# A change to a kernel

A Trainium2 kernel in raw Bass. Each change is traced through the code before it is run; then its result is given, and at the end why.

## The inputs

From the reference program:

~~~python
D_MODEL = 1024
BATCH = 1
SEQ = 256
DEPTH = 1
CHUNK = 64
Q_BLOCK = 128
HEAD_DIM = 64
D_MIX = D_MODEL
SB_HEADS = 8
SB_WIDTH = SB_HEADS * HEAD_DIM
RW_WIDTH = D_MIX - SB_WIDTH
RW_HEADS = RW_WIDTH // HEAD_DIM
DECAY_LORA = 64
AAA_LORA = 64
GATE_LORA = 128
RW_PROJ = 3 * RW_WIDTH + DECAY_LORA + AAA_LORA + GATE_LORA
PROJ_WIDTH = 3 * SB_WIDTH + RW_PROJ
D_FF = 2816
FFN_HALF = 0.5
RMS_EPS = 1e-6
LNX_EPS = 64e-5
GRID_W = 64
CTX_LEN = 256
EPS = 1e-6
N_HEADS = 8
HEAD_DIM_2 = D_MODEL // 16
QK_W = N_HEADS * 2 * HEAD_DIM_2
V_W = N_HEADS * 2 * HEAD_DIM_2
ATTN_SCALE = HEAD_DIM_2 ** -0.5
ROT_FREQS = HEAD_DIM_2 // 4
ROPE_BASE = 10000.0
LAMBDA_STD = 0.1
F_GROUPS = 4
F_GROUP_DIM = D_MODEL // 8
F_W = F_GROUPS * F_GROUP_DIM
Q_OFF = 0
K_OFF = Q_OFF + QK_W
V_OFF = K_OFF + QK_W
F_OFF = V_OFF + V_W
GA_OFF = F_OFF + F_W
GF_OFF = GA_OFF + D_MODEL
PROJ_W = GF_OFF + D_MODEL
N_GROUPS = 4
EXPERTS_PER_GROUP = 4
N_EXPERTS = N_GROUPS * EXPERTS_PER_GROUP
def setup_inputs(seed=0):
    out = dict(first_inputs(seed))
    for name, value in second_inputs(seed + 1).items():
        if name != "x":
            out[name + "_2"] = value
    return out
def setup_inputs(seed=0):
    import zlib
    import numpy as np
    out = dict(_drawn_inputs(seed))
    spreads = {}
    factors = {'sb_q_norm': 3.624,
     'sb_k_norm': 3.914,
     'rw_w2': 5.597,
     'rw_a0': 3.681,
     'rw_k_k': 4.615,
     'rw_k_a': 3.308,
     'rw_ln_w': 3.91,
     'rw_ln_b': 8.0,
     'norm_ffn2': 3.319,
     'b_mod_2': 3.524,
     'norm1_g_2': 8.0,
     'norm2_g_2': 6.545,
     'lam_q1_2': 64.0,
     'lam_k1_2': 64.0,
     'lam_q2_2': 5.192,
     'lam_k2_2': 4.702,
     'subln_g_2': 8.0,
     'b_router_group_2': 8.0,
     'b_router_expert_2': 8.0,
     'final_g_2': 8.106}
    for name, (base, spread) in spreads.items():
        noise = np.random.default_rng([zlib.crc32(name.encode()), seed]).standard_normal(out[name].shape)
        drawn = base * np.exp(spread * noise) if base else spread * noise
        out[name] = __import__('jax').numpy.asarray(drawn.astype(out[name].dtype))
    for name, factor in factors.items():
        out[name] = (out[name] * factor).astype(out[name].dtype)
    return out
~~~

## The kernel

This version passes the check below. Parts that the changes do not touch are left out, as marked.

~~~python
from contextlib import ExitStack
import numpy as np
import concourse.bass as bass
from concourse import mybir
P = 128
F32 = mybir.dt.float32
F32R = mybir.dt.float32r
U32 = mybir.dt.uint32
ACT = mybir.ActivationFunctionType
ALU = mybir.AluOpType
AX_X = mybir.AxisListType.X
T = 256
TT = T // P
# ... lines 14 to 35 left out
for _n, _w in (("ident", 128), ("eps", 2), ("ones", 128), ("dft_d", 256), ("dft_n", 1024), ("iota", 64), ("rev", 16), ("fold", 32), ("half", 2), ("neg_half", 2),
# ... lines 37 to 39 left out
def constant_table():
# ... lines 41 to 45 left out
    put("ident", np.eye(P))
# ... lines 47 to 76 left out
    put("iota", np.tile(np.arange(64), (P, 1)))
# ... lines 78 to 116 left out
def build(nc, a, out):
    ctx = ExitStack()
    with ctx:
        shared = {
# ... lines 121 to 140 left out
                         ("logits_kept_a", 1), ("final_a", 1)],
            "dve_once": [("first_lo", 2), ("mu_rest", 1), ("q_gain", 1), ("ctx_lo", 1), ("n4_lo", 1),
                         ("logits_kept_v", 1), ("picked_0", 1), ("rounds", 1),
                         ("gain_kept", 2), ("n6_gained", 3), ("n6_inv", 2)],
# ... lines 145 to 151 stand in the diff
                                  ("scaled", 2, ("n1", "n2", "n3", "ctx", "n4", "n5")),
                                  ("turned", 4, ("n1", "n2", "n3", "ctx", "n4", "n5")),
                                  ("cols_a", 4, ("ctx", "n4", "n5")),
                                  ("cols_v", 4, ("ctx", "n4", "n5")),
# ... lines 156 to 158 left out
            in_parts = {("ss", "n2"): 4, ("ss", "n3"): 4, ("ss", "n4"): 4,
                        ("scaled", "n1"): 3, ("scaled", "n2"): 3, ("scaled", "n3"): 3, ("scaled", "n4"): 3,
                        ("turned", "n1"): 7, ("turned", "n2"): 7, ("turned", "n3"): 7}
            shared["each_" + what] = [(f"{tag}_{what}", in_parts.get((what, tag), count)) for tag in tags]
        sems, base = {}, {}
        for group, events in shared.items():
            count = 0
            for name, n in events:
                base[name] = (group, count)
                count += n
        def S(name):
            group = base.get(name, (name, 0))[0]
            if group not in sems:
                sems[group] = ctx.enter_context(nc.semaphore(group))
            return sems[group]
        def W(name, n):
            before = base.get(name, (name, 0))[1]
            return S(name), n + before if before else n
        def sb(name, shape):
            return ctx.enter_context(nc.sbuf_tensor(name, shape, F32))
        def with_r(name, shape):
            whole = sb(name, shape)
            offset = nc.sbuf_base - 4 * int(np.prod(shape[1:]))
            return whole, nc.alloc_sbuf_tensor_at(name + "_r", shape, F32R, offset=offset)
        ring, ring_r = with_r("ring", [P, RING * SLOT])
        cst, cst_r = with_r("cst", [P, N_CONST])
        vec = sb("vec", [P, N_VEC])
        x = sb("x", [P, TT, D])
        hall, hall_r = with_r("hall", [P, 2, KT, T])
        gb, gb_r = with_r("gb", [P, 2, D])
        arena, arena_r = with_r("arena", [P, 27 * 1024])
# ... lines 190 to 195 stand in the diff
            return cst[:, at:at + n]
        def V(name, i=0):
            at, _ = VEC_AT[name]
            return vec[:, at + i:at + i + 1]
        def A(blk, n=1024, off=0):
            return arena[:, blk * 1024 + off:blk * 1024 + off + n]
        def AR(blk, n=1024, off=0):
            return arena_r[:, blk * 1024 + off:blk * 1024 + off + n]
        def tiles(blk, k=4, n=T, off=0):
            return A(blk, k * n, off).rearrange("p (k n) -> p k n", k=k)
        ident, ones, head_mean = C("ident"), C("ones"), C("head_mean")
# ... lines 207 to 236 left out
        def hi(n):
# ... lines 238 to 243 left out
            return AR(blocks[n % HI_RING], SLOT)
# ... lines 245 to 248 left out
        def win_hi(j):
            block = (23, 21, 17, 25, None, 23, 25, None, 4, 25, 7, None, 5)[j]
            whole = gb_r[:, :, :].rearrange("p g n -> p (g n)") if block is None else AR(block, SLOT)
# ... lines 252 to 297 left out
        hid, hid_lo, hid_hi = (m.rearrange("p (b f n) -> p b f n", b=2, f=2) for m in (A(20), AR(20), AR(12)))
# ... lines 299 to 340 left out
        both_hi, both_lo = (AR(j, 4096).rearrange("p (c k n) -> p c k n", c=2, k=KT) for j in (23, 2))
# ... lines 342 to 355 left out
        four_hi, four_lo = (AR(j).rearrange("p (k n) -> p k n", k=4) for j in (13, 14))
        heads_hi, y_mix_hi, y_mix_lo = (AR(j, 2048).rearrange("p (k n) -> p k n", k=8) for j in (23, 2, 4))
# ... lines 358 to 367 left out
        logit = cst[:, past + 1884:past + 1948].rearrange("p (t n) -> p t n", t=TT)
        x4_t = hall[:, 1]
        h_sel = A(0, 2048).rearrange("p (k u n) -> p k u n", k=KT, u=2)
        hs, hs_t = A(5, 512), A(5, 512, 512).rearrange("p (k n) -> p k n", k=4)
        def by_twos(m, order):
# ... lines 373 to 384 stand in the diff
                     (13, 32), (14, 32), (15, 8), (16, 32), (17, 2), (18, 2), (19, 32), (20, 32), (21, 32), (22, 1),
# ... lines 386 to 391 stand in the diff
            return ps[:, b0:b0 + 2, :].rearrange("p b (f n) -> p (b f) n", f=2)
        gate_row = nc.dram_tensor("gate_row", (1, 2, D), F32, kind="Internal").ap()
        early = CONSTS["ident"][1] + CONSTS["eps"][1]
        block = ctx.enter_context(nc.Block())
        w_four = a["w_four_out_2"].rearrange("(k p) n -> p k n", p=P)
# ... lines 397 to 403 left out
        def _(sp):
# ... lines 405 to 409 left out
            def c256(name, c):
                return w_cols[name][:, :, bass.ds(c * 256, 256)]
            def r256(name, c):
                return w_rows[name][:, bass.ds(c * 2, 2), :]
# ... lines 414 to 438 left out
            for j, c in enumerate([6 + c for c in RW_ORDER] + list(range(6))):
# ... lines 440 to 447 left out
            for j, c in enumerate(W2_ORDER):
# ... lines 449 to 459 left out
            def load_expert(m, four, u=0):
                w, c = (w_gu[m // 4], m % 4 // 2) if m < 8 else (w_dn, m % 4 // 2)
                src = w.rearrange("(q i) c p k n -> q i c p k n", i=4)[bass.ds(four, 1), 2 * u + m % 2, c, :, :, :].squeeze(0)
                parts = exp_slot(m, u)
                n = src.shape[1] // len(parts)
                for j, part in enumerate(parts):
# ... lines 466 to 536 left out
        def _(pool):
# ... lines 538 to 550 left out
            for m in (inv_t, inv_tt):
                pool.tensor_copy(m, C("eye_st").unsqueeze(1).broadcast_to([P, 16, CH])).then_inc(S("inv_init"), 1)
            for level in range(6):
                if level == 1:
                    pool.wait_ge(*W("gram_k", 4))
                for t in range(TT):
# ... lines 557 to 560 left out
                    pool.tensor_tensor(level_a[level % 2][:, s8, :], ab_t[:, s8, :],
                                       C("levels")[:, level * CH:(level + 1) * CH].unsqueeze(1).broadcast_to(
# ... lines 563 to 574 left out
        def _(pe):
# ... lines 576 to 579 left out
            def mm(out_, lhsT, rhs, start=True, stop=True, group=False):
                return pe.matmul(out_, lhsT, rhs, start=start, stop=stop, skip_group_check=group)
# ... lines 582 to 1077 left out
            for t in (1, 0):
# ... lines 1079 to 1081 left out
                for g in range(4):
                    m = mm(ps[:, 2 * t + g // 2, (g % 2) * T:(g % 2 + 1) * T], f_t[:, g, t * P:(t + 1) * P],
                           C("dft_d"))
                    if g % 2:
                        m.then_inc(S("dft_1"), 1)
            def turn_heads(j):
                pe.wait_ge(*W("heads_scaled", j + 1))
                for h in range(2 * j, 2 * j + 2):
                    for t in range(TT):
                        m = pe.transpose(ps[:, 4 + j, (h % 2) * T + t * P:(h % 2) * T + (t + 1) * P],
                                         heads[:, t, h, :], ident)
# ... lines 1093 to 1097 left out
            dft_n = C("dft_n").rearrange("p (t c n) -> p t c n", t=TT, c=2)
# ... lines 1099 to 1107 left out
            for c in range(2):
                split_weight(N_FO + c)
                w = [z.rearrange("p (k n) -> p k n", k=4) for z in (hi(N_FO + c), lo(N_FO + c))]
                by_pair = ((0, (0, 1)), (0, (2, 3)), (1, (0, 1, 2, 3)))
                for half_, ks in by_pair:
                    pe.wait_ge(*W("four_lo", 1 if c == 0 and ks == (0, 1) else 2))
                    for m_ in (2 * half_, 2 * half_ + 1):
                        for k in ks:
                            m = mm3(ps[:, 2 * c + half_, (m_ % 2) * T:(m_ % 2 + 1) * T],
                                    [z[:, k, m_ * P:(m_ + 1) * P] for z in w], [four_hi[:, k, :], four_lo[:, k, :]],
                                    start=k == 0 and m_ % 2 == 0, stop=k == 3, group=True)
# ... lines 1119 to 1130 left out
            for c in range(4):
# ... lines 1132 to 1134 left out
                for f, t in [(f, t) for t in range(TT) for f in range(2)] if c == 3 else [
                        (f, t) for f in range(2) for t in range(TT)]:
                    for h in range(2):
                        m = mm3(ps[:, 2 * t + h, :],
                                [y[:, 2 * c + f, t * P:(t + 1) * P] for y in (y_mix_hi, y_mix_lo)],
                                [w[:, f, h * 512:(h + 1) * 512] for w in (hi_rows(n), lo_rows(n))],
                                start=c == 0 and f == 0, stop=c == 3 and f == 1, group=True)
# ... lines 1142 to 1146 left out
            for t in range(TT):
                for c in range(2):
# ... lines 1149 to 1152 left out
                    for k in range(4):
                        m = pe.transpose(ps[:, 4 + 2 * t + c, k * P:(k + 1) * P], quarter[:, k, :], ident)
                    m.then_inc(S("n5_turned"), 1)
            pe.wait_ge(*W("route_w", 1))
            for t in range(TT):
                pe.wait_ge(*(W("n5_cols_v", 2) if t else W("n5_cols_a", 2)))
                for c in range(2):
                    for g in range(4):
                        m = mm(ps[32 * g:32 * g + 32, 2 * t, 0:P], w_gain[:, 4 * c + g, :],
                               x4_t[:, 4 * c + g, t * P:(t + 1) * P], start=c == 0, stop=c == 1, group=True)
                m.then_inc(S("logits_t"), 1)
            for t in range(TT):
                pe.wait_ge(*(W("logits_kept_v", 1) if t else W("logits_kept_a", 1)))
                m = mm(ps[:, 1, 32 * t:32 * t + 20], logits_t[:, t * P:(t + 1) * P], C("fold")[:, 0:20])
            m.then_inc(S("logits"), 1)
            pe.wait_ge(*W("x4_done", 4))
            for t in range(TT):
                for h in range(2):
                    m = mm(ps[:, 4 + 2 * t + h, :], ident, x[:, t, h * 512:(h + 1) * 512], stop=False, group=True)
            m.then_inc(S("gathered"), 1)
            pe.wait_ge(*W("chosen", 1))
            before = C("causal")[:, 0:P]
            sel = rt(4).rearrange("p (t e) -> p t e", t=TT)
            mm(ps[:, 1, 0:32], before, rt(4), stop=False)
# ... lines 1177 to 1179 left out
            def scatter(n, h, sem=None):
                for t in range(TT):
                    for j, y in enumerate((y_hi, y_lo)):
                        if t == 0:
                            pe.wait_ge(*W(("y_hi", "y_lo")[j], n(h + 1, 2)))
                        m = mm(ps[:, 4 + 2 * t + h, :], pick_t[:, t, :], y[:, h, :], start=False, stop=False,
                               group=True)
# ... lines 1187 to 1192 left out
            def gather_two(ks):
                for k in ks:
                    for t in range(TT):
                        for z in (xn_hi, xn_lo):
                            m = mm(ps[:, 2 + k // 2 % 2, (k % 2) * T:(k % 2 + 1) * T], z[:, t, k * P:(k + 1) * P],
                                   pick[:, t].rearrange("p u n -> p (u n)"), start=t == 0 and z is xn_hi,
                                   stop=t == 1 and z is xn_lo)
# ... lines 1200 to 1203 left out
            for k in range(KT):
                if k == 4:
                    pe.wait_ge(*W("rounds", 1))
                for t in range(TT):
                    m = mm(ps[:, (2, 3, 0, 1)[k // 2], (k % 2) * P:(k % 2 + 1) * P], xn[:, t, k * P:(k + 1) * P],
                           pick_0[:, t, :], start=t == 0, stop=t == 1)
# ... lines 1210 to 1212 left out
            def turn(pair, u):
                n = lambda a, per=1: nth(a, pair, u, per)
                for w in range(2):
                    for c in range(2):
# ... lines 1217 to 1222 left out
                        for k in range(4):
                            for e in range(2):
                                m = mm(ps[e * SLOTS:(e + 1) * SLOTS, w, :],
                                       h_sel[:, 4 * c + k, 1 - u, e * SLOTS:(e + 1) * SLOTS], two[e][k],
                                       start=c == 0 and k == 0, stop=c == 1 and k == 3, group=True)
# ... lines 1228 to 1230 left out
                if u == 0:
                    pe.wait_ge(*W("picked", pair + 1))
                    pe.wait_ge(*W("xn_lo", 1))
                    gather_two(range(4))
                else:
                    pe.wait_ge(*W("pick_t", n(1)))
# ... lines 1237 to 1239 left out
                for k in range(4):
                    m = pe.transpose(ps[:, 0, k * P:(k + 1) * P], hs[:, k * P:(k + 1) * P], ident)
                m.then_inc(S("hs_turned"), 1)
                if u == 0:
                    pe.wait_ge(*W("pick_t", n(1)))
                    scatter(n, 0)
                    pe.wait_ge(*W("h_sel_v", pair * 4 + 6))
                    pe.wait_ge(*W("h_sel_a", pair * 4 + 6))
# ... lines 1248 to 1258 stand in the diff
                    pe.wait_ge(*W("h_sel_v", pair * 4 + 8))
                    pe.wait_ge(*W("h_sel_a", pair * 4 + 8))
                for c in range(2):
                    two = [exp_rows(8 + 2 * c + e, u) for e in range(2)]
                    for e in range(2):
                        expert_weight(8 + 2 * c + e, pair, u)
                    for f, h in (((0, 0), (0, 1), (1, 0), (1, 1)), ((0, 0), (1, 0), (0, 1), (1, 1)))[c]:
                        for e in range(2):
                            m = mm(ps[e * SLOTS:(e + 1) * SLOTS, 2 + h, :],
                                   hs_t[:, 2 * c + f, e * SLOTS:(e + 1) * SLOTS],
                                   two[e][f][:, h * 512:(h + 1) * 512], start=c == 0 and f == 0,
                                   stop=c == 1 and f == 1, group=True)
# ... lines 1271 to 1274 left out
                pe.wait_ge(*W("pick_t", n(2)))
# ... lines 1276 to 1280 left out
            for h in range(2):
                if h == 0:
                    pe.wait_ge(*W("pick_t", n_r * (E // 2) + 1))
                scatter(lambda a, per: n_r * (E // 2 * per) + a, h, "moe_sum")
        @block.scalar
        def _(act):
            def f(out_, in_, func, **kw):
                return act.activation(out_, in_, func, **kw)
# ... lines 1289 to 1317 left out
            def norm_cols_hi(tag, gain, ks=range(KT)):
                for k in ks:
                    act.wait_ge(*W(tag + "_turned", min(k + 1, KT - 1)))
                    f(h_hi[:, k, :], turned_at(k), ACT.Copy, scale=gain(k)).then_inc(S(tag + "_hi"), 1)
            def split(n, it=None, per=0):
# ... lines 1323 to 1333 left out
                f(hi(n), slot(n), ACT.Copy).then_inc(S("w_hi"), 1)
# ... lines 1335 to 1339 left out
            for g in range(2):
                act.wait_ge(*(W(f"w_in_slot{N_FFN1 % RING}", 16) if g else W("first_in", 16)))
                f(hi_cols(N_FFN1)[:, 4 * g:4 * g + 4, :], cols(N_FFN1)[:, 4 * g:4 * g + 4, :], ACT.Copy).then_inc(
# ... lines 1343 to 1367 left out
            def high_in(j):
                n = N_WIN + j
                act.wait_ge(*W(f"w_in_slot{n % RING}", 16 * (n // RING + 1)))
                f(win_hi(j), cols(n), ACT.Copy).then_inc(S("win_hi"), 1)
# ... lines 1372 to 1382 left out
            def copy_out(j):
                act.wait_ge(*W("w_used", N_WIN + j + 1))
                bank = ps[:, j % 4, :].rearrange("p (f n) -> p f n", f=2)
                if j < 7:
                    if j == 0:
                        act.wait_ge(*W("mu_rest", 1))
                    for g in range(2):
                        tile = 2 * RW_ORDER[j] + g
                        m = f(mixed(j, g), bank[:, g, :], ACT.Copy, scale=mu_rest[:, tile:tile + 1])
# ... lines 1392 to 1397 left out
                f(o, bank, ACT.Copy).then_inc(S("win_copied"), 1)
# ... lines 1399 to 1419 left out
            f(w_end, w_in_.rearrange("p k (c n) -> p k c n", n=CH)[:, :, :, CH - 1], ACT.Copy).then_inc(
# ... lines 1421 to 1425 left out
            for h in range(2):
                act.wait_ge(*W("lora_g", h + 1))
                f(g_rw[:, 2 * h:2 * h + 2, :], ps[:, 4 + h, :].rearrange("p (f n) -> p f n", f=2),
                  ACT.Copy).then_inc(S("g_copied"), 1)
# ... lines 1430 to 1453 left out
            for t in range(TT):
                act.wait_ge(*W("b_turned", t + 1))
                f(b_tok[:, t, :], ps[:, 4 + t, :], ACT.Copy).then_inc(S("b_tok"), 1)
# ... lines 1457 to 1461 left out
            for t in range(TT):
                act.wait_ge(*W("k_turned", t + 1))
                f(k_tok[:, t, :], ps[:, 6 + t, :], ACT.Copy).then_inc(S("k_tok"), 1)
# ... lines 1465 to 1478 left out
            def keep_mod(b):
                act.wait_ge(*W("w_used", N_WMOD + 8 * (b + 1)))
                f(mod_rows[:, 512 * b:512 * (b + 1)], ps[:, 6 + b % 2, :], ACT.Copy).then_inc(S("mod_kept"), 1)
# ... lines 1482 to 1500 left out
            f(mix[0], banks(2), ACT.Copy).then_inc(S("sb_kept"), 1)
            keep_mod(0)
            for level in range(1, 6):
# ... lines 1504 to 1506 left out
                for t in range(TT):
# ... lines 1508 to 1511 left out
                    f(inv_x[:, 8 * t:8 * t + 8, :], ps[:, t, :].rearrange("p (i n) -> p i n", n=CH),
                      ACT.Copy).then_inc(S("x_kept"), 1)
            for c in range(NCH):
# ... lines 1515 to 1517 left out
                f(rhs_z[rows_, c % 2, :], ps[rows_, 0, :], ACT.Copy).then_inc(S("rhs_kept"), 1)
                act.wait_ge(*W("rec_y", c + 1))
                f(y_rw[:, :, c * CH:(c + 1) * CH], ps[:, 2 + c % 2, 0:256].rearrange("p (k n) -> p k n", k=4),
                  ACT.Copy).then_inc(S("y_kept"), 1)
# ... lines 1522 to 1549 left out
            def ctx_columns():
# ... lines 1551 to 1557 left out
                f(both_hi[:, 0], ctx_h, ACT.Copy).then_inc(S("ctx_high"), 1)
            def ctx_keys(j):
                act.wait_ge(*W("ctx_part", j + 1))
                f(k_all[:, 2 * j:2 * j + 2, 0:T], ps[:, j, :].rearrange("p (f n) -> p f n", f=2), ACT.Copy).then_inc(
# ... lines 1562 to 1571 left out
            f(both_hi[:, 1], hall[:, 1], ACT.Copy).then_inc(S("n4_high"), 1)
# ... lines 1573 to 1575 left out
            def keep_product(j):
                act.wait_ge(*W("w_used", N_WIN2 + j + 1))
                b0 = 2 * (j % 2) if j < 14 else 0
                if j == 3:
                    b0 = 6
                    f(k_all[:, 2 * j:2 * j + 2, 0:T], ps[:, b0:b0 + 2, 0:T], ACT.Copy)
                if j < 8:
                    if j >= 2:
                        act.wait_ge(*W("roped", j - 1))
                    f(rope_raw[j % 2], halves(3 + j) if j < 3 else ps[:, 6:8, T:2 * T] if j == 3 else halves(b0),
                      ACT.Copy).then_inc(S("w2_copied"), 1)
                elif j < 12:
                    f(v_all[:, :, (j - 8) * 256:(j - 7) * 256], banks(b0), ACT.Copy).then_inc(S("w2_copied"), 1)
                else:
                    o = f_t if j < 14 else ga if j < 18 else gf
                    first = 2 * ((j - 12) % 2 if j < 14 else (j - 14) % 4)
                    f(o[:, first:first + 2, :], halves(b0), ACT.Copy).then_inc(S("w2_copied"), 1)
# ... lines 1593 to 1605 left out
            def keep_head(h):
                act.wait_ge(*W("att_o", h + 1))
                f(heads[:, :, h, :], ps[:, 1, 0:T].rearrange("p (t n) -> p t n", t=TT), ACT.Copy).then_inc(
# ... lines 1609 to 1618 left out
            for h in range(8):
# ... lines 1620 to 1627 left out
                for t in range(TT):
# ... lines 1629 to 1631 left out
                    f(att_t[h % 2][:, :, t * P:(t + 1) * P], ps[:, 2 + t, :].rearrange("p (k n) -> p k n", k=4),
                      ACT.Copy).then_inc(S("att_t"), 1)
# ... lines 1634 to 1642 left out
            for t in (1, 0):
                for g in range(2):
                    act.wait_ge(*W("dft_1", 2 * (1 - t) + g + 1))
                    f(dft_mid[:, t, 2 * g:2 * g + 2, :], halves(2 * t + g), ACT.Copy).then_inc(S("dft_mid"), 1)
            def heads_high(j):
                act.wait_ge(*W("heads_turned", j + 1))
                f(heads_hi[:, 2 * j:2 * j + 2, :], halves(4 + j), ACT.Copy, scale=small[:, 44:45]).then_inc(
# ... lines 1650 to 1656 left out
            for g in range(2):
# ... lines 1658 to 1660 left out
                f(four_t[:, 2 * g:2 * g + 2, :], halves(g), ACT.Copy).then_inc(S("four_t"), 1)
                act.wait_ge(*W("four_t", g + 1))
                f(four_hi[:, 2 * g:2 * g + 2, :], four_t[:, 2 * g:2 * g + 2, :], ACT.Copy).then_inc(S("four_hi"), 1)
# ... lines 1664 to 1670 left out
            for c in range(4):
                s2 = slice(2 * c, 2 * c + 2)
                split(N_O2 + c)
                act.wait_ge(*W("y_mix", c + 1))
                f(y_mix_hi[:, s2, :], y_mix[:, s2, :], ACT.Copy).then_inc(S("y_mix_hi"), 1)
            act.wait_ge(*W("w_used", N_O2 + 2))
# ... lines 1677 to 1682 stand in the diff
            fetch(ACT.Sqrt)
            act.wait_ge(*W("route_bias", 1))
            f(logit_bias, ps[:, 7, 0:20], ACT.Copy).then_inc(S("route_c0"), 1)
            for t in range(TT):
# ... lines 1687 to 1691 left out
                if t == 0:
                    for c in range(2):
                        act.wait_ge(*W("n5_turned", c + 1))
                        f(x4_t[:, 4 * c:4 * c + 4, 0:P], ps[:, 4 + c, :].rearrange("p (k n) -> p k n", k=4),
                          ACT.Copy).then_inc(S("n5_cols_a"), 1)
            act.wait_ge(*W("logits_t", 1))
            f(logits_t[:, 0:P], ps[:, 0, 0:P], ACT.Copy).then_inc(S("logits_kept_a"), 1)
            for t in range(TT):
                act.wait_ge(*W("n5_inv", t + 1))
                f(xn[:, t, :].rearrange("q (c k p) -> q c k p", c=2, k=4),
                  x[:, t, :].rearrange("q (c p k) -> q c k p", c=2, k=4), ACT.Copy,
                  scale=rstd[:, t:t + 1]).then_inc(S("n5_scaled"), 1)
            fetch(ACT.Exp)
            act.wait_ge(*W("route_max", 1))
            f(rt(7, 8), rt(6, 8), ACT.Exp).then_inc(S("route_exp"), 1)
            act.wait_ge(*W("route_diff", 1))
            f(rt(9, 2), rt(24, 2), ACT.Exp).then_inc(S("route_exp"), 1)
            f(AR(2).rearrange("p (j n) -> p j n", n=P), ones.unsqueeze(1).broadcast_to([P, 8, P]), ACT.Copy,
# ... lines 1710 to 1720 left out
            f(xn_hi, xn, ACT.Copy).then_inc(S("xn_hi"), 1)
            def turn(pair, u):
# ... lines 1723 to 1729 left out
                f(hs_t, ps[:, 0, :].rearrange("p (k n) -> p k n", k=4), ACT.Copy).then_inc(S("hs_t"), 1)
# ... lines 1731 to 1733 left out
                for h in range(2):
                    act.wait_ge(*W("y_full", n(h + 3, 2)))
                    f(y_hi[:, h, :], y_e[:, h, :], ACT.Copy).then_inc(S("y_hi"), 1)
# ... lines 1737 to 1756 left out
            f(xn[:, 1, 0:512], xn[:, 1, 0:512], ACT.Copy, scale=rstd[:, 1:2]).then_inc(S("final_a"), 1)
        @block.vector
        def _(v):
            steps = [0]
            def link(ins):
                steps[0] += 1
                ins.then_inc(S("v_step"), 1)
                v.wait_ge(*W("v_step", steps[0]))
            stt, ts, tt = v.scalar_tensor_tensor, v.tensor_scalar, v.tensor_tensor
            def norm_rows(tag):
                for t in range(TT):
                    v.wait_ge(*W(tag + "_root", t + 1))
                    link(v.reciprocal(rstd[:, t:t + 1], rstd[:, t:t + 1]))
                    for part in ((slice(0, 512), slice(512, 1024)) if t else (slice(0, D),)):
                        ts(xn[:, t, part], x[:, t, part], rstd[:, t:t + 1], None, ALU.mult).then_inc(
                            S(tag + "_scaled"), 1)
            def split(n, it=None, per=0):
                v.wait_ge(*W("w_hi", at(n_split(n) + 1, it, per)))
                tt(lo(n), slot(n), hi(n), ALU.subtract).then_inc(S("w_lo"), 1)
            def norm_cols_lo(tag, gain, ks=range(KT)):
                for k in ks:
                    v.wait_ge(*W(tag + "_hi", k + 1 if k < KT - 2 else KT))
                    stt(h_lo[:, k, :], turned_at(k), gain(k), h_hi[:, k, :], ALU.mult, ALU.subtract).then_inc(
                        S(tag + "_lo"), 1)
            def norm_cols(tag, gain, shift=None, b0=0, c=1):
                for k in range(4):
# ... lines 1783 to 1785 left out
                    if shift:
                        m = ts(o, src, gain(k), shift(k), ALU.mult, ALU.add)
                    else:
                        m = ts(o, src, gain(k), None, ALU.mult)
# ... lines 1790 to 1796 left out
            def ffn(n0, tag):
                def chunk(i, it=None):
# ... lines 1799 to 1812 left out
                    tt(h_low, h, h_high, ALU.subtract).then_inc(S(tag + "_hidden"), 1)
# ... lines 1814 to 1827 left out
            for g in range(2):
                part = slice(4 * g, 4 * g + 4)
                v.wait_ge(*W("w_hi" if g else "first_hi", 1))
                tt(lo_cols(N_FFN1)[:, part, :], raw_cols(N_FFN1)[:, part, :], hi_cols(N_FFN1)[:, part, :],
                   ALU.subtract).then_inc(S("w_lo" if g else "first_lo"), 1)
# ... lines 1833 to 1836 left out
            for g in range(2):
                half_ = slice(g * P, (g + 1) * P)
                tt(lo_cols(n)[:, :, half_], raw_cols(n)[:, :, half_], hi_cols(n)[:, :, half_], ALU.subtract).then_inc(
                    S("w_lo" if g else "first_lo"), 1)
            ts(mu_rest, vec[:, VEC_AT["rw_mu"][0]:VEC_AT["rw_mu"][0] + 14], -1.0, 1.0, ALU.mult, ALU.add).then_inc(
# ... lines 1842 to 1844 left out
            def mod_columns():
                for q, r, j, gain in ((0, 0, 0, None), (0, 1, 4, None), (1, 0, 1, "norm1_g_2"),
# ... lines 1847 to 1849 left out
                    if q < 2:
                        turned = ps[:, 0, q * 256:(q + 1) * 256].rearrange(
                            "p (h j r) -> p j h r", h=2, j=4)[:, :, :, r]
                        two = lambda m: m.rearrange("p (j h) -> p j h", h=2)
                        m = tt(two(c_), turned, two(vec[:, at_b:at_b + 8]), ALU.add)
                    else:
                        for h in range(2):
                            half_ = slice(h * HD, (h + 1) * HD)
                            turned = ps[half_, 1, 16 * (q - 2):16 * (q - 1)].rearrange(
# ... lines 1859 to 1865 left out
            def low_in(j):
                n = N_WIN + j
                v.wait_ge(*W("win_hi", j + 1))
                tt(lo_cols(n), slot(n).rearrange("p (k n) -> p k n", k=KT), win_hi(j), ALU.subtract).then_inc(S("win_lo_v"), 1)
# ... lines 1870 to 1875 left out
            ts(small[:, 20:21], V("sb_q_norm"), 0.125, None, ALU.mult).then_inc(S("q_gain"), 1)
# ... lines 1877 to 1893 left out
            tt(sig_w, cum, sig_w, ALU.subtract).then_inc(S("cum"), 1)
# ... lines 1895 to 1897 left out
            for k in range(4):
                ts(kk[:, k, :], xk[:, k, :], V("rw_k_k", k), None, ALU.mult).then_inc(S("kk_raw"), 1)
# ... lines 1900 to 1928 left out
            for j, src, scale, w in ((0, kk, "neg_half", w_ex), (1, xr, "half", w_in_)):
                for q in range(2):
                    stt(arz[:, q, :, :, j, :].rearrange("p k c n -> p (k c) n"), chunks(src),
                        C(scale)[:, q:q + 1], chunks(w), ALU.mult, ALU.mult).then_inc(S("arz"), 1)
# ... lines 1933 to 1942 left out
            for t in range(TT):
                v.wait_ge(*W("v_turned", t + 1))
                for q in range(2):
                    ts(vz[:, q, t, :], ps[:, 6 + t, :], C("half")[:, q:q + 1], None, ALU.mult).then_inc(
# ... lines 1947 to 1951 left out
            for sem, ab, rb, b0 in (("gram_b", ab_t, rb_t, 0), ("gram_k", ak_t, rk_t, 4)):
                for j in range(4):
                    v.wait_ge(*W(sem, j + 1))
                    src = ps[:, b0 + j, :].rearrange("p (i w n) -> p i w n", w=2, n=CH)
                    for w, o, mask in ((0, ab, "strict"), (1, rb, "incl")):
                        tt(o[:, 4 * j:4 * j + 4, :], src[:, :, w, :],
                           C(mask).unsqueeze(1).broadcast_to([P, 4, CH]), ALU.mult).then_inc(S(sem + "_masked"), 1)
# ... lines 1959 to 2028 left out
            for j in range(2):
                v.wait_ge(*W("y_mean", j + 1))
                tt(y_c[:, 2 * j:2 * j + 2, :], y_rw[:, 2 * j:2 * j + 2, :],
                   ps[:, j, :].rearrange("p (f n) -> p f n", f=2), ALU.subtract).then_inc(S("y_centred"), 1)
# ... lines 2033 to 2053 left out
            for t in range(TT):
                v.wait_ge(*W("ctx_root", t + 1))
                link(v.reciprocal(small[:, 24 + t:25 + t], small[:, 24 + t:25 + t]))
                ts(ctx_x[:, t, :], ctx_x[:, t, :], small[:, 24 + t:25 + t], None, ALU.mult).then_inc(
# ... lines 2058 to 2060 left out
            def ctx_columns():
# ... lines 2062 to 2067 left out
                tt(both_lo[:, 0], ctx_h, both_hi[:, 0], ALU.subtract).then_inc(S("ctx_lo"), 1)
# ... lines 2069 to 2076 left out
            tt(both_lo[:, 1], hall[:, 1], both_hi[:, 1], ALU.subtract).then_inc(S("n4_lo"), 1)
            l0 = VEC_AT["lam_q1_2"][0]
            tt(small[:, 34:36], vec[:, l0:l0 + 2], vec[:, l0 + 2:l0 + 4], ALU.mult).then_inc(S("lam_prod"), 1)
            ts(small[:, 44:45], V("subln_g_2"), 1.0 - LAM_INIT, None, ALU.mult).then_inc(S("head_gain"), 1)
# ... lines 2081 to 2103 left out
            def row_max(n):
# ... lines 2105 to 2108 left out
                ts(small[:, 28 + 2 * t:30 + 2 * t], mx, -HD ** -0.5, None, ALU.mult).then_inc(S("att_max"), 1)
            def combine(n):
# ... lines 2111 to 2118 left out
                link(ts(o, probs[n % 4][:, 0, :], s_[:, 0:1], None, ALU.mult))
# ... lines 2120 to 2124 left out
            link(tt(small[:, 45:46], small[:, 33:34], small[:, 32:33], ALU.subtract))
            link(ts(small[:, 45:46], small[:, 45:46], -LAM_INIT, None, ALU.add))
# ... lines 2127 to 2133 left out
            def four_rest(g):
                v.wait_ge(*W("four_hi", g + 1))
                tt(four_lo[:, 2 * g:2 * g + 2, :], four_t[:, 2 * g:2 * g + 2, :], four_hi[:, 2 * g:2 * g + 2, :],
                   ALU.subtract).then_inc(S("four_lo"), 1)
            def heads_low(j):
                v.wait_ge(*W("heads_hi", j + 1))
                stt(heads_lo[:, 2 * j:2 * j + 2, :], ps[:, 4 + j, :].rearrange("p (f n) -> p f n", f=2), small[:, 44:45],
                    heads_hi[:, 2 * j:2 * j + 2, :], ALU.mult, ALU.subtract).then_inc(S("heads_lo"), 1)
# ... lines 2142 to 2172 left out
            for c in range(4):
# ... lines 2174 to 2183 left out
                tt(y_mix_lo[:, s2, :], y_mix[:, s2, :], y_mix_hi[:, s2, :], ALU.subtract).then_inc(
# ... lines 2185 to 2190 left out
            link(v.tensor_reduce(shift_sum, w_shift.rearrange("p k n -> p n k"), AX_X, ALU.add))
# ... lines 2192 to 2206 left out
            r16 = lambda j: rt(j).rearrange("p (t e) -> p t e", t=TT)
            r4 = lambda j: rt(j, 8).rearrange("p (t e) -> p t e", t=TT)
            r1 = lambda j: rt(j, 2)
            b16 = lambda m: m.unsqueeze(2).broadcast_to([P, TT, 16])
            b4 = lambda m: m.unsqueeze(2).broadcast_to([P, TT, 4])
            rev16 = C("rev").unsqueeze(1).broadcast_to([P, TT, 16])
            rev4 = C("rev")[:, 0:4].unsqueeze(1).broadcast_to([P, TT, 4])
# ... lines 2214 to 2228 left out
            rev44 = C("rev")[:, 0:4].unsqueeze(1).unsqueeze(1).broadcast_to([P, TT, 4, 4])
            e44 = lambda j: rt(j).rearrange("p (t g e) -> p t g e", t=TT, g=4)
            g8 = lambda j: rt(j, 8).rearrange("p (t g) -> p t g", t=TT)
            b44 = lambda j: g8(j).unsqueeze(3).broadcast_to([P, TT, 4, 4])
            e = step(v.tensor_reduce(g8(12), of_expert, AX_X, ALU.max))
            g = step(v.tensor_reduce(r1(2), of_group, AX_X, ALU.max))
# ... lines 2235 to 2237 left out
            tt(r4(6), of_group, b4(r1(2)), ALU.subtract).then_inc(S("route_max"), 1)
# ... lines 2239 to 2244 left out
            e = step(v.tensor_reduce(g8(11), e44(14), AX_X, ALU.max))
            after(g)
            g = step(v.tensor_reduce(r1(5), r4(1), AX_X, ALU.max))
# ... lines 2248 to 2254 left out
            e = step(v.tensor_reduce(g8(15), e44(10), AX_X, ALU.max))
# ... lines 2256 to 2258 left out
            g = step(tt(g8(8), g8(15), g8(12), ALU.subtract))
# ... lines 2260 to 2264 left out
            e = step(v.tensor_reduce(g8(11), e44(14), AX_X, ALU.max))
# ... lines 2266 to 2270 left out
            tt(rt(4), rt(13), rt(16), ALU.add).then_inc(S("chosen"), 1)
            v.tensor_reduce(r1(24), g8(8), AX_X, ALU.add).then_inc(S("route_diff"), 1)
            v.wait_ge(*W("chosen", 1))
            p = step(ts(rt(21), rt(4), 1.0, 1e6, ALU.subtract, ALU.mult))
            turned = lambda m: m.rearrange("p (t e) -> p e t", t=TT)
            tab = lambda m, r: m[:, 32 * r:32 * r + 32].rearrange("p (e t) -> p e t", t=TT)
            v.wait_ge(*W("places", 1))
            link(tt(rt(20), rt(4), ps[:, 1, 0:32], ALU.mult))
            tt(tab(pos_tab, 0), turned(rt(20)), turned(rt(21)), ALU.add).then_inc(S("tables"), 1)
            v.wait_ge(*W("tables", 1))
            def build_pick(o, i):
                for t in range(TT):
                    for e in range(2):
                        p_ = pos_tab[:, bass.ds(i * 4 + (2 * e + t), 1)]
                        m = ts(o[:, t, e * SLOTS:(e + 1) * SLOTS], C("iota"), p_, None, ALU.is_equal)
                return m
            def build_two(pair):
                build_pick(pick[:, :, 0, :], pair * 2 + 1)
                build_pick(pick[:, :, 1, :], pair * 2 + 2).then_inc(S("picked"), 1)
            def build_pick_s(i):
                for t in range(TT):
# ... lines 2292 to 2298 stand in the diff
                       mod(2, k), ALU.mult, ALU.add).then_inc(S("h_sel_v"), 1)
            build_pick(pick_0, 0).then_inc(S("picked_0"), 1)
            v.wait_ge(*W("places", 2))
            link(v.tensor_reduce(rt(22, 1), ps[:, 0, 32:48], AX_X, ALU.max))
            for r in range(1, 4):
                m = ts(rt(23, 4)[:, r:r + 1], rt(22, 1), float(SLOTS * r), None, ALU.is_gt)
            link(m)
            link(v.tensor_reduce(rt(22, 1), rt(23, 4)[:, 1:4], AX_X, ALU.add))
            link(ts(rt(22, 1), rt(22, 1), 1.0, None, ALU.add))
            v.tensor_copy(n_rounds.bitcast(U32), rt(22, 1)).then_inc(S("rounds"), 1)
            for k in (0, 1, 4, 5):
                v.wait_ge(*(W("gathered", 2) if k >= 4 else W("first_rows", 1)))
                ts(h_sel[:, k, 1, :], ps[:, 0 if k >= 4 else 2, (k % 2) * P:(k % 2 + 1) * P], mod(3, k), mod(2, k),
                   ALU.mult, ALU.add).then_inc(S("h_sel_v"), 1)
            for r in range(1, 4):
                ts(tab(pos_tab, r), tab(pos_tab, 0), -float(SLOTS * r), None, ALU.add).then_inc(S("tables"), 1)
            ts(pos_tab[:, 128:144], C("iota")[:, 0:16], 0.0, None, ALU.mult).then_inc(S("tables"), 1)
            v.wait_ge(*W("tables", 5))
            build_two(0)
            v.wait_ge(*W("route_exp", 2))
            link(v.tensor_reduce(r1(17), r4(7), AX_X, ALU.add))
            link(ts(r1(18), r1(9), 1.0, None, ALU.add))
            link(tt(r1(17), r1(17), r1(18), ALU.mult))
            link(v.reciprocal(r1(17), r1(17)))
            link(tt(r1(18), r1(17), r1(9), ALU.mult))
# ... lines 2324 to 2333 stand in the diff
            tt(xn_lo, xn, xn_hi, ALU.subtract).then_inc(S("xn_lo"), 1)
            v.wait_ge(*W("rounds", 1))
            n_r = v.value_load(n_rounds[0:1, 0:1].bitcast(U32), min_val=1, max_val=4)
            def turn(pair, u):
                n = lambda a, per=1: nth(a, pair, u, per)
# ... lines 2339 to 2343 left out
                    select((0, 1))
                    v.wait_ge(*W("gathered", pair * 4 + 6))
                    select((4, 5))
                    v.wait_ge(*W("gathered", pair * 4 + 7))
                    build_two(pair + 1)
# ... lines 2349 to 2356 stand in the diff
                    v.wait_ge(*(W("w_used", n(N_EXP + 12, 12)) if h else W("down_first", n(1))))
                    v.wait_ge(*W("y_lo", n(h + 1, 2)))
                    stt(y_e[:, h, :], ps[:, 2 + h, :], gate_s, gb[:, 1, h * 512:(h + 1) * 512], ALU.mult,
                        ALU.mult).then_inc(S("y_full"), 1)
                for h in range(2):
                    v.wait_ge(*W("y_hi", n(h + 3, 2)))
                    tt(y_lo[:, h, :], y_e[:, h, :], y_hi[:, h, :], ALU.subtract).then_inc(S("y_lo"), 1)
# ... lines 2364 to 2376 left out
            for t in range(TT):
# ... lines 2378 to 2380 left out
                if t == 0:
                    m = ts(xn[:, 0, :], xn[:, 0, :], rstd[:, 0:1], None, ALU.mult)
# ... lines 2383 to 2399 left out
~~~

## The check

Each version is built for the chip and then run in the instruction-level simulator with its race detector on. The run must end, and the outputs must be finite and agree with the reference within bounds. A version can fail by a data race, a semaphore race, a deadlock, NaN or inf, wrong values, a read of memory that it has not written, or a refusal by the build. The simulator fills memory that was never written with NaN and refuses most reads of bytes that still belong to an earlier tile. The race detector takes semaphore waits and drains, with what follows from them, as order. Queue order serves between TensorE's matmuls and transposes, except in the row-tile case below; on another engine it does not order a compute instruction's write after an earlier compute instruction's read, whatever the distance. It also counts as data races, when nothing orders them, two engines on one PSUM bank and 32-partition quadrant, reads included; two matmuls from different row tiles of one tiling mode into one bank and quadrant; and two Pool instructions in which different Q7 cores both read or both write the same 16 partitions, the cores being counted from each operand's start partition. A wait on an engine's compute instruction covers its earlier compute instructions. Most reads of SBUF or PSUM bytes last written under another tensor's name are refused, padding included.

## Change 1, to the kernel above

~~~diff
--- before.py
+++ after.py
@@ -145,7 +145,7 @@
             "dve_out": [("sb_out", 4), ("y_centred", 2), ("rw_out", 1)],
             "dve_tail": [("lam_prod", 1), ("head_gain", 1), ("y_four", 2), ("y_mix", 4),
                          ("route_w", 1), ("route_shift", 1), ("n5_inv", 2),
-                         ("route_max", 1), ("chosen", 1), ("route_diff", 1), ("tables", 10), ("xn_lo", 1)],
+                         ("route_max", 1), ("chosen", 1), ("route_diff", 1), ("tables", 14), ("xn_lo", 1)],
         }
         for what, count, tags in (("ss", 2, ("n1", "n2", "n3", "ctx", "n4", "n5", "n6")),
                                   ("root", 2, ("n1", "n2", "n3", "ctx", "n4", "n5", "n6")),
@@ -190,6 +190,7 @@
         modc = sb("modc", [P, 48])
         small = sb("small", [P, 72])
         c_pad = sb("c_pad", [P, KT, 32])
+        picker, picker_r = with_r("picker", [P, 2 * P + 8])
         ps = ctx.enter_context(nc.psum_tensor("ps", [P, 8, 512], F32))
         def C(name):
             at, n = CONSTS[name]
@@ -373,12 +374,14 @@
             return m.rearrange(f"q (c {order}) -> q c f p", c=2, f=2)
         y_e = A(2).rearrange("p (h n) -> p h n", h=2)
         y_hi, y_lo = (AR(j).rearrange("p (h n) -> p h n", h=2) for j in (9, 2))
-        pick_0, pick_s = (A(3, 256, j).rearrange("p (t n) -> p t n", t=TT) for j in (0, 256))
+        pick_0, pick_s = (m(3, 256, j).rearrange("p (t n) -> p t n", t=TT) for m, j in ((A, 0), (AR, 256)))
+        turner = [picker_r[:, 0:P + 4], picker_r[:, P + 4:2 * P + 8]]
+        gates_now = picker_r[:, P:P + 8]
         pick = AR(3, 512, 512).rearrange("p (t u n) -> p t u n", t=TT, u=2)
         xn_hi, xn_lo = (AR(j, 2048).rearrange("p (t n) -> p t n", t=TT) for j in (23, 25))
-        gates_now, gate_s = A(4, 4, 288), A(4, 1, 296)
+        gate_s = A(4, 1, 296)
         pick_t = cst_r[:, past + 1588:past + 1844].rearrange("p (t n) -> p t n", t=TT)
-        pos_tab, gate_tab = A(4, 144), A(4, 136, 144)
+        pos_tab, gate_tab = A(4, 144), A(4, 272, 720)
         n_rounds = A(4, 1, 280)
         rt_at, rt_end = {}, 320
         for j, n in ((1, 8), (2, 2), (3, 8), (4, 32), (5, 2), (6, 8), (7, 8), (8, 8), (9, 2), (10, 32), (11, 8), (12, 8),
@@ -386,6 +389,7 @@
                      (23, 4), (24, 2)):
             rt_at[j], rt_end = rt_end, rt_end + n
         rt = lambda j, n=32: A(4, n, rt_at[j])
+        gate_high = AR(4, 32, rt_at[13])
         first_eps = small[:, 71:72]
         EPS_COL, LNX_COL = C("eps")[:, 0:1], C("eps")[:, 1:2]
         def banks(b0):
@@ -1248,11 +1252,10 @@
                     gather_two(range(4, 8))
                     scatter(n, 1)
                 pe.wait_ge(*W("picked_s", n(1)))
+                pe.wait_ge(*W("turner", 2))
                 for t in range(TT):
-                    pe.transpose(ps[:, 1, t * P:(t + 1) * P], pick_s[:, t, :], ident)
-                for t in range(TT):
-                    m = mm(ps[:, 1, T:T + 2], pick_s[:, t, :], gates_now.rearrange("p (e t) -> p t e", t=TT)[:, t, :],
-                           start=t == 0, stop=t == 1)
+                    m = mm(ps[:, 1, t * P:(t + 1) * P + 4], pick_s[:, t, :], turner[t], start=t == 0, stop=t == 1,
+                           group=True)
                 m.then_inc(S("pick_turned"), 1)
                 pe.wait_ge(*W("hs_t", n(1)))
                 if u == 0:
@@ -1677,6 +1680,8 @@
             f(AR(9).rearrange("p (j n) -> p j n", n=P), ones.unsqueeze(1).broadcast_to([P, 8, P]), ACT.Copy,
               scale=0.0).then_inc(S("y_zero"), 1)
             f(pick_t, cst[:, 0:256].rearrange("p (t n) -> p t n", t=TT), ACT.Copy, scale=0.0).then_inc(S("y_zero"), 1)
+            for j in (0, P + 8):
+                f(picker_r[:, j:j + P], ident, ACT.Copy).then_inc(S("turner"), 1)
             act.wait_ge(*W("y_zero", 2))
             for sem, n in (("y_full", 2), ("y_hi", 2), ("pick_t", 1)):
                 act.sem_inc(S(sem), n)
@@ -2292,7 +2297,7 @@
                     for e in range(2):
                         p_ = pos_tab[:, bass.ds(i * 4 + (2 * e + t), 1)]
                         ts(pick_s[:, t, e * SLOTS:(e + 1) * SLOTS], C("iota"), p_, None, ALU.is_equal)
-                v.tensor_copy(gates_now, gate_tab[:, bass.ds(i * 4, 4)]).then_inc(S("picked_s"), 1)
+                v.tensor_copy(gates_now, gate_tab[:, bass.ds(i * 8, 8)]).then_inc(S("picked_s"), 1)
             def select(ks):
                 for k in ks:
                     ts(h_sel[:, k], ps[:, 2, (k % 2) * T:(k % 2 + 1) * T].rearrange("p (u n) -> p u n", u=2), mod(3, k),
@@ -2324,10 +2329,15 @@
             link(tt(r16(13), r16(13), b16(r1(17)), ALU.mult))
             link(tt(r16(16), r16(16), b16(r1(18)), ALU.mult))
             link(tt(rt(19), rt(13), rt(16), ALU.add))
+            link(v.tensor_copy(gate_high, rt(19)))
+            link(tt(rt(19), rt(19), gate_high, ALU.subtract))
+            by_pair = lambda m: m.rearrange("p (t i e) -> p i t e", t=TT, e=2)
             for r in range(4):
-                v.tensor_copy(tab(gate_tab, r), turned(rt(19))).then_inc(S("tables"), 1)
-            ts(gate_tab[:, 128:136], C("iota")[:, 0:8], 0.0, None, ALU.mult).then_inc(S("tables"), 1)
-            v.wait_ge(*W("tables", 10))
+                of_round = gate_tab[:, 64 * r:64 * r + 64].rearrange("p (i t w e) -> p w i t e", t=TT, w=2, e=2)
+                for w, m in ((0, rt(13)), (1, rt(19))):
+                    v.tensor_copy(of_round[:, w], by_pair(m)).then_inc(S("tables"), 1)
+            ts(gate_tab[:, 256:272], C("iota")[:, 0:16], 0.0, None, ALU.mult).then_inc(S("tables"), 1)
+            v.wait_ge(*W("tables", 14))
             build_pick_s(0)
             v.wait_ge(*W("gathered", 3))
             v.wait_ge(*W("xn_hi", 1))
@@ -2349,8 +2359,10 @@
                 v.wait_ge(*W("pick_turned", n(1)))
                 for e in range(2):
                     s = slice(e * SLOTS, (e + 1) * SLOTS)
-                    v.tensor_copy(gate_s[s, :], ps[s, 1, T + e:T + e + 1]).then_inc(S("gate_s"), 1)
-                v.tensor_copy(pick_t, ps[:, 1, 0:T].rearrange("p (t n) -> p t n", t=TT)).then_inc(S("pick_t"), 1)
+                    parts = ps[s, 1, P:P + 4].rearrange("p (w e) -> p e w", e=2)[:, e:e + 1, :]
+                    v.tensor_reduce(gate_s[s, :], parts, AX_X, ALU.add).then_inc(S("gate_s"), 1)
+                v.tensor_copy(pick_t, ps[:, 1, 0:2 * P + 8].rearrange("p (t n) -> p t n", n=P + 4)[:, :, 0:P]).then_inc(
+                    S("pick_t"), 1)
                 build_pick_s(n(1))
                 v.wait_ge(*W("gate_s", n(2, 2)))
                 for h in range(2):
~~~

### Trace

1. The hunks in order.
- a. `tables` count 10 to 14 in `dve_tail`; shifts the base of `xn_lo`.
- b. New SBUF tensor `picker` [128, 264] F32 with alias `picker_r` (F32R).
- c. `pick_s` becomes an `arena_r` view; `turner[0]` = `picker_r` columns 0:132, `turner[1]` = 132:264; `gates_now` = 128:136; `gate_tab` moves to block 4, offsets 720:992.
- d. `gate_high` = `arena_r` view of the bytes of `rt(13)`.
- e. TensorE: transposes and gate matmuls replaced by two matmuls into PSUM bank 1; new wait `turner` 2.
- f. ScalarE: two copies of `ident` into `picker_r`, incrementing `turner`.
- g. `build_pick_s` copies 8 gate values.
- h. VectorE: high/low split of the gates, 8 table copies, wait `tables` 14.
- i. VectorE reads of bank 1 take new columns.

2. Is the `tables` count right? Increments: 1 (`pos_tab` 0), 3, 1, then 4×2 = 8, then 1. The total is 14, matching the declaration and the wait. `xn_lo` goes through `W`, so its base follows. VectorE waits for 14 before the `xn_lo` increment.

3. Does `gate_tab` overlap the `rt` area? `rt` starts at 320. Printed sizes: 8+2+8+32+2+8+8+8+2+32+8+8 = 126; 32+32+8+32+2+2+32+32+32+1 = 205; 4+2 = 6. That is 337, ending at 657 < 720. The table ends at 992 ≤ 1024. Other printed block 4 users, `AR(4, 2048)` (`y_mix_lo`, `win_hi`), cover the same block as the old `gate_tab`, in an earlier phase.

4. Is all of `gate_tab` written? Per r, the 64 columns are (i=8, t=2, w=2, e=2). `of_round[:, w]` has shape [i, t, e], and `by_pair` on 32 columns gives t=2, i=8, e=2, the same shape. Both w cover the 64 columns; 256:272 is zeroed. Reads `i*8 : i*8+8`: i=0 gives 0:8, i=13 gives 104:112 (round 1, pair 5), i=33 gives 264:272. The old table allowed i up to 33 (136/4 − 1), so the range is kept. `pos_tab` uses column i*4+2e+t = expert·2+t with expert = 2i+e, which agrees with `(t i e)`.

5. Is all of `picker` written before the matmul reads it? ScalarE writes 0:128 and 136:264; VectorE writes 128:136 through `gates_now`. `turner[0]` = [ident | t0 gates (w e)]; `turner[1]` = [t1 gates (w e) | ident]. TensorE waits `picked_s` n(1) and `turner` 2. All three writes and the read use the name `picker_r`. `turner` is not in `shared`, so it is a fresh semaphore with two increments from one engine; the wait for 2 stays met in every turn. The two ScalarE copies write disjoint columns, and the `y_zero` wait follows unchanged.

6. The matmuls into bank 1. t=0: out 0:132, `start=True`; columns 0:128 = pick_s[0]ᵀ, 128:132 = partial gates. t=1: out 128:260, `start=False`; rhs column 0:4 (gates of t1) lands on 128:132, ident on 132:260. The Trainium skill, "PSUM — Partial Sum Buffer", states that `first_mm` clears the written bits over the whole bank on the quadrants written, and that a later matmul adds where the bit is set and overwrites where it is clear. Output spans 128 partitions (2·SLOTS = 128). So 128:132 accumulates and 132:260 overwrites. 260 ≤ 512 fits the bank. Width 132 is even and starts are at 0 and 128; both operands are F32R. The Trainium skill does not say of a further limit on F32R widths.

7. The read-back in hunk i. `ps[:, 1, 0:264]` is viewed as t×132, then `[:, :, 0:128]`: t=0 reads 0:128, t=1 reads 132:260. Columns 260:264 are not touched. `parts` = columns 128:132 as (w e) → [e, w]; the slice e gives [64, 1, 2], reduced over w into `gate_s[s]` [64, 1]: high plus low for expert e on partitions e·64. One PSUM input, fp32 SBUF output. `gate_s` increments remain 2 per turn, `pick_t` 1.

8. Precision. `pick_s` and `ident` are 0/1, exact in F32R. The high part is written through `gate_high` (F32R, rounded), and low = `rt(19)` − `gate_high`. The copy into `gates_now` leaves high unchanged and rounds low, a second-order error. Each slot picks one token, so the sum returns the gate.

9. Names. `gate_high` is written under `arena_r` and then read as `rt(13)` under `arena`: `for w, m in ((0, rt(13)), (1, rt(19)))`. The check refuses most reads of bytes last written under another tensor's name. Does this apply to the `with_r` pair? Printed lines give both directions: `f(hi(n), slot(n))` and `cst`/`cst_r` (`pick_t`), and block 2 and block 4 are written as `AR` and later as `A`. A read under `arena` of bytes written under `arena_r` is not printed elsewhere; `tt(lo_cols(n), slot(n)...)` with `raw_cols` suggests ring bytes read in two views, but those definitions are left out. The subtraction reads `gate_high` under its own name, while the table copy deliberately does not.

10. Following this. `alloc_sbuf_tensor_at(name + "_r", ...)` creates a distinct tensor name over the same bytes. The sequence on `rt(13)`: written as `arena` by `tt(r16(13), ...)`, read by the sum into `rt(19)`, overwritten as `arena_r` by `v.tensor_copy(gate_high, rt(19))`, then read as `arena` at r=0, w=0. The printed split lines always read a high part through its `_r` view: `tt(xn_lo, xn, xn_hi)`, `tt(y_lo, y_e, y_hi)`, `tt(four_lo, four_t, four_hi)`. The new copy is the one printed read that crosses names, and the stated rule covers it. It occurs on every schedule.

11. Ordering on VectorE. The write to `gate_high` follows the read of `rt(13)` in a `link`ed instruction, so the write is ordered. TensorE read `rt(4)` only. The in-place subtraction and the table copies follow `link` waits.

12. Write-after-read on `gates_now` and `pick_s`. `build_pick_s(n(1))` comes after `v.wait_ge(pick_turned n(1))`, which the last matmul increments; matmuls complete in order. Bank 1 reuse in the next turn: TensorE waits `picked_s`, incremented by the VectorE copy after the bank 1 reads, which covers them. The first `pick_s` write under `arena_r` replaces bytes only, and its reads use the same name.

13. Space: `picker` adds 264·4 = 1056 bytes per partition; `RING`, `SLOT` and `N_CONST` are left out, so no total can be formed.

14. Weighing. Counts, layouts, PSUM bits and waits close. The open fault is step 10: the first `v.tensor_copy(of_round[:, 0], by_pair(rt(13)))` reads under `arena` bytes last written under `arena_r`. It comes before the first new matmul and does not depend on timing. The doubt is whether the simulator treats the fixed-offset alias as the same owner. The forecast is a refused read of another tensor's bytes.

Verdict before the run: it reads memory that it has not written, or goes out of bounds (chance of passing: 45 in 100).

### Result

The version read memory that it had not written, or went out of bounds.

~~~text
RuntimeError: Attempt to read data for sbuf tensor arena (id: 16) accessed memory that's potentially conflicting with
  - arena_r_53 (line 182, 
~~~

## Trying a fix

Step 10 found this. `arena` (id 16) is the reader `rt(13)`; `arena_r_53` owns the bytes, and line 182 fits the aliasing return in `with_r`; the message is cut there. The repair must read the rounded gates as `gate_high`; no other printed crossing needs mending.

~~~diff
--- before.py
+++ after.py
@@ -2335,5 +2335,5 @@
             for r in range(4):
                 of_round = gate_tab[:, 64 * r:64 * r + 64].rearrange("p (i t w e) -> p w i t e", t=TT, w=2, e=2)
-                for w, m in ((0, rt(13)), (1, rt(19))):
+                for w, m in ((0, gate_high), (1, rt(19))):
                     v.tensor_copy(of_round[:, w], by_pair(m)).then_inc(S("tables"), 1)
             ts(gate_tab[:, 256:272], C("iota")[:, 0:16], 0.0, None, ALU.mult).then_inc(S("tables"), 1)
~~~

Both halves of the table now come from the name that wrote them, and the bytes, shape and counts stay the same: `gate_high` has 32 columns, as `rt(13)` has, and its write is followed by a `link` wait. The copy from F32R to F32 keeps the rounded value. What remains is what the early stop hid: the F32R matmuls 132 columns wide, accumulation over part of bank 1, and a cross-name read in left-out lines. A pass is likelier than not. Chance of passing: 80 in 100.

The patched version passed the check.

The pass confirms that the `rt(13)` read was what stopped the run and that no second fault lay behind it in this check; the patched version was not run on a chip. The patch only quiets the check: the copy reads the same address in the same order and moves the same bytes. It adds no wait and gives up no part of the change, and the printed code shows no other place to mend.

## Why change 1 failed

The deciding rule is the check's own: most reads of bytes last written under another tensor's name are refused, this VectorE copy among them. Before the change `rt(13)` was written and read as `arena` only in the printed lines. The `link` waits already order the read after the write, and the Trainium skill, "DMA: Bandwidth & Descriptors", notes for DMA that a float32r source is read as float32. The code indicates that only the checker objects; no chip run is shown.

The trace in hindsight. Step 10 decided it, and it holds. Step 9 raised the question, but its statement that printed lines give both directions goes too far: none of its printed examples is shown to read, under one name, bytes last written under the other. Step 12 is wrong about the next use of bank 1: the next turn first writes it with the `ps[e * SLOTS:(e + 1) * SLOTS, w, :]` matmuls at w=1, which come before the `picked_s` wait. The printed wait that covers VectorE's reads is `pe.wait_ge(*W("pick_t", n(2)))` late in each turn, so the conclusion stands. Step 3's list of block 4 users leaves out `both_lo`, whose `AR(2, 4096)` spans blocks 2 to 5.

Recounts hold: `tables` 1+3+1+8+1 = 14, `rt` ending at 657, `gate_tab` ending at 992, `picker` 1056 bytes. The result settles step 14's doubt: the fixed-offset alias counts as a separate tensor. The space question of step 13 was settled once the changed version had been built, and the patched version's pass settles the F32R width doubt of step 6, in this check only. Step 4's limit of i at 33 was inferred from the old table size, and step 9's remark on `raw_cols` rested on left-out definitions.

To carry over. When two tensor names cover the same bytes, as a buffer and its F32R alias do, the check wants most reads, a VectorE copy's among them, to use the name under which those bytes were last written. When a change moves a write to the other name, check every later read of those bytes up to their next write.
